# A change to a kernel

A Trainium2 kernel in Tile for eight cores. Each change is traced through the code before it is run; then its result is given, and at the end why.

## The inputs

From the reference program:

~~~python
D_MODEL = 1024
BATCH = 1
SEQ = 512
DEPTH = 1
DEC_BATCH = 1
DEC_SEQ = 512
PAST_LEN = 128
GRID_W = 64
POOL_WINDOWS = (2, 4, 8, 16)
POOL_GROUP = 128
POOL_WIDTH = POOL_GROUP * len(POOL_WINDOWS)
N_HEADS = 8
N_KV_HEADS = 2
HEAD_DIM = 64
Q_WIDTH = N_HEADS * HEAD_DIM
KV_WIDTH = N_KV_HEADS * HEAD_DIM
ROPE_THETA = 10000.0
Q_BLOCK = 128
IN_WIDTH = POOL_WIDTH + Q_WIDTH + 2 * KV_WIDTH + 2 * D_MODEL
N_KEYS = 128
N_EXPERTS = N_KEYS * N_KEYS
PEER_HEADS = 8
PEER_QDIM = 256
PEER_HALF = PEER_QDIM // 2
PEER_TOPK = 16
TOKEN_CHUNK = 128
EPS = 1e-6
kernel_name = "hybrid_pool_gqa_peer_encoder"
_drawn_inputs = setup_float32
def setup_float32(seed: int = 0) -> dict:
    key = jax.random.key(0)
    ks = jax.random.split(key, 17)
    f32 = jnp.float32
    nrm = lambda k, shape: jax.random.normal(k, shape, f32)
    return {
        "x_prompt": nrm(ks[0], (BATCH, SEQ, D_MODEL)),
        "x_sample": nrm(ks[1], (DEC_BATCH, DEC_SEQ, D_MODEL)),
        "g_mix": 1.0 + 0.05 * nrm(ks[2], (DEPTH, D_MODEL)),
        "w_in": nrm(ks[3], (DEPTH, D_MODEL, IN_WIDTH)) * D_MODEL ** -0.5,
        "pool_w": nrm(ks[4], (DEPTH, len(POOL_WINDOWS), POOL_GROUP, POOL_GROUP)) * POOL_GROUP ** -0.5,
        "pool_scale": 1.0 + 0.1 * nrm(ks[5], (DEPTH, POOL_WIDTH)),
        "q_norm": 1.0 + 0.05 * nrm(ks[6], (DEPTH, HEAD_DIM)),
        "k_norm": 1.0 + 0.05 * nrm(ks[7], (DEPTH, HEAD_DIM)),
        "w_pool_out": nrm(ks[8], (DEPTH, POOL_WIDTH, D_MODEL)) * POOL_WIDTH ** -0.5,
        "w_attn_out": nrm(ks[9], (DEPTH, Q_WIDTH, D_MODEL)) * Q_WIDTH ** -0.5,
        "w_out": nrm(ks[10], (DEPTH, D_MODEL, D_MODEL)) * D_MODEL ** -0.5,
        "g_ffn": 1.0 + 0.05 * nrm(ks[11], (DEPTH, D_MODEL)),
        "w_query": nrm(ks[12], (DEPTH, D_MODEL, PEER_HEADS * PEER_QDIM)) * D_MODEL ** -0.5,
        "sub_keys": nrm(ks[13], (DEPTH, PEER_HEADS, 2, N_KEYS, PEER_HALF)) * PEER_HALF ** -0.5,
        "expert_u": nrm(ks[14], (DEPTH, N_EXPERTS, D_MODEL)) * D_MODEL ** -0.5,
        "expert_v": nrm(ks[15], (DEPTH, N_EXPERTS, D_MODEL)) * 0.25,
        "g_final": 1.0 + 0.05 * nrm(ks[16], (D_MODEL,)),
    }
def setup_float32(seed=0):
    import zlib
    import numpy as np
    out = dict(_drawn_inputs(seed))
    spreads = {}
    factors = {'q_norm': 8.0, 'k_norm': 8.0}
    for name, (base, spread) in spreads.items():
        noise = np.random.default_rng([zlib.crc32(name.encode()), seed]).standard_normal(out[name].shape)
        drawn = base * np.exp(spread * noise) if base else spread * noise
        out[name] = __import__('jax').numpy.asarray(drawn.astype(out[name].dtype))
    for name, factor in factors.items():
        out[name] = (out[name] * factor).astype(out[name].dtype)
    return out
def setup_inputs():
    return {k: jnp.asarray(v).astype(jnp.bfloat16) for k, v in setup_float32(0).items()}
~~~

## The kernel

This version passes the check below. Parts that the changes do not touch are left out, as marked.

~~~python
import numpy as np
import concourse.bass as bass
from concourse import mybir
from concourse.masks import make_identity
F32 = mybir.dt.float32
BF = mybir.dt.bfloat16
I32 = mybir.dt.int32
A = mybir.AluOpType
ACT = mybir.ActivationFunctionType
AX = mybir.AxisListType
RG = [list(range(8))]
EPS = 1e-6
# ... lines 13 to 17 left out
def kernel(tc, ins, outs):
    import ml_dtypes
    nc = tc.nc
    pid = nc.sync.partition_id()
# ... lines 22 to 27 left out
    rope_np = np.stack([cos, sin], 1).reshape(4, 128, 2, 64).transpose(1, 2, 0, 3).astype(np.float32).copy()
    band = np.zeros((4, 512, 512), np.float64)
    tt = np.arange(512)
    for g, w in enumerate((2, 4, 8, 16)):
        lo = np.clip(tt - w // 2, 0, 512)
        hi = np.clip(tt + w - w // 2, 0, 512)
        for o in range(512):
            band[g, lo[o]:hi[o], o] += 1.0 / (hi[o] - lo[o])
            band[g, o, o] -= 1.0
    band_np = band.reshape(4, 4, 128, 512).transpose(0, 2, 1, 3).reshape(4, 128, 2048).astype(ml_dtypes.bfloat16)
    sel_np = np.zeros((8, 2), np.float32)
    sel_np[np.arange(8), np.arange(8) % 2] = 1.0
# ... lines 40 to 45 stand in the diff
    from contextlib import ExitStack
    with ExitStack() as es:
        main = es.enter_context(tc.sbuf_pool(name="main", bufs=1))
        psum = es.enter_context(tc.psum_pool(name="psum", bufs=1))
        def ps(shape, dt=F32, tag="mm", bufs=3):
            return psum.tile(shape, dt, tag=tag, bufs=bufs, name="ps_" + tag)
        def tp(shape, dt=BF):
            return psum.tile(shape, dt, tag="tp", bufs=2, name="ps_tp")
        def slot(tag, shape, name):
            return main.tile(shape, BF, tag=tag, bufs=1, name=name)
        ident = main.tile([128, 128], BF, name="ident")
# ... lines 57 to 59 left out
        mhalf = main.tile([128, 16], F32, name="mhalf")
        G.memset(mhalf[:], -0.5)
        ET = mybir.EngineType
        p1 = tc.sbuf_pool(name="p1", bufs=1)
        P1 = p1.__enter__()
        xo = main.tile([128, 1024], BF, name="xo")
        gs_nat = P1.tile([16, 128], BF, name="gs_nat")
        rope_t = P1.tile([128, 2, 4, 64], F32, name="rope_t")
        gqk = P1.tile([128, 2, 64], BF, name="gqk")
        wraw = P1.tile([128, 8, 320], BF, tag="g5", name="wraw")
        sel = P1.tile([128, 2], F32, name="sel")
        grp = pid // 4
        pg = pid // 2
        xn = []
        def load_x(u):
# ... lines 75 to 97 stand in the diff
        bandt = P1.tile([128, 4, 512], BF, tag="k4", name="bandt")
        pw = P1.tile([128, 128], BF, name="pw")
        pscb = P1.tile([128, 1], BF, name="pscb")
        wg = []
        for n in range(4):
            t = slot("u%d" % n, [128, 8, 512], "wg")
            SY.dma_start(out=t[:], in_=w_in[:, :, 1280 + n * 512:1280 + (n + 1) * 512])
            wg.append(t)
            if n == 0:
                SY.dma_start(out=bandt[:], in_=band_d[bass.ds(pg, 1)].squeeze(0).rearrange("p (t n) -> p t n", t=4))
                SY.dma_start(out=pw[:], in_=ins["pool_w"][0, bass.ds(pg, 1)].squeeze(0))
                SY.dma_start(out=pscb[:], in_=ins["pool_scale"][0, bass.ds(pg * 128, 128)].unsqueeze(1))
        un = {}
        def load_u(i):
            un[i] = main.tile([128, 1024], BF, tag="un", bufs=4, name="un")
            SY.dma_start(out=un[i][:], in_=ins["expert_u"][0, i * 128:(i + 1) * 128, :])
        wap = slot("sA", [128, 8, 1024], "wap")
        SY.dma_start(out=wap[:, 0:4], in_=ins["w_attn_out"][0].rearrange("(g d) n -> d g n", d=128))
        SY.dma_start(out=wap[:, 4:8], in_=ins["w_pool_out"][0].rearrange("(g d) n -> d g n", d=128))
        wout = slot("sB", [128, 8, 1024], "wout")
        SY.dma_start(out=wout[:], in_=ins["w_out"][0].rearrange("(k p) n -> p k n", p=128))
        for i in range(4):
            load_u(i)
        wq = []
        wq_v = ins["w_query"][0].rearrange("(k p) c -> p k c", p=128)
        mansched = tc.manual_schedule(engines={ET.PE, ET.DVE, ET.Activation})
        mansched.__enter__()
        for w in range(3):
            pt = ps([128, 8, 128], BF, tag="m1")
            for k in range(8):
# ... lines 128 to 134 stand in the diff
            pt = tp([128, 8, 128])
            for k in range(8):
                PE.transpose(pt[:, k, :], xn[u][:, k * 128:(k + 1) * 128], ident[:])
            return pt
        def x_evac(u, pt, eng):
            (V.tensor_copy if eng is V else S.copy)(xT[:, :, u * 128:(u + 1) * 128], pt[:])
        def x_square(u):
            sq = P1.tile([128, 1024], BF, tag="sq", bufs=1, name="sq")
# ... lines 143 to 153 stand in the diff
        wf = P1.tile([128, 8, 128], F32, tag="PT", bufs=1, name="wf")
        tabs = P1.tile([128, 2, 4, 2, 64], F32, name="tabs")
        gf = P1.tile([128, 2, 64], F32, name="gf")
        def zqk(s):
            zq = ps([128, 4, 128], tag="m1")
            yield zq
            for t in range(4):
                u = s * 4 + t
                for k in range(8):
                    PE.matmul(zq[:, t, :], lhsT=xT[:, k, u * 128:(u + 1) * 128], rhs=whi[:, k, 0:128], start=(k == 0), stop=False)
# ... lines 164 to 191 stand in the diff
                o = tabs[:, 1, :, cq, :].rearrange("p t (h b d) -> p t h b d", h=2, b=2)[:, :, :, ab, :]
                i0 = rope_t[:, 1].rearrange("p t (h b d) -> p t h b d", h=2, b=2)[:, :, :, ab, :]
# ... lines 194 to 216 stand in the diff
            t2 = P1.tile([128, 4, 128], F32, tag="t2", bufs=1, name="t2")
            t3 = P1.tile([128, 4, 128], F32, tag="xr", bufs=2, name="t3")
            nr = P1.tile([128, 3, 4, 2], F32, tag="nr", bufs=2, name="nr")
            S.activation(out=t3[:], in_=zq[:], func=ACT.Square, scale=0.125)
            V.tensor_tensor(out=t1[:], in0=zq[:], in1=tabs[:, 0].rearrange("p t c d -> p t (c d)"), op=A.mult)
            V.tensor_reduce(out=nr[:, 0].rearrange("p t c -> p (t c)"), in_=t3[:].rearrange("p t (c d) -> p (t c) d", c=2), axis=AX.X, op=A.add)
            V.scalar_tensor_tensor(out=nr[:, 1], in0=rx[:, 1, s * 4:s * 4 + 4].unsqueeze(2).to_broadcast([128, 4, 2]), scalar=EPS,
                                   in1=nr[:, 0], op0=A.mult, op1=A.add)
            G.tensor_tensor(out=nr[:, 2], in0=nr[:, 1], in1=mhalf[:, 0:8].rearrange("p (t c) -> p t c", c=2), op=A.pow)
            v5 = lambda ap: ap.rearrange("p t (c b d) -> p (t c) b d", c=4, b=2)
            for ab in range(2):
# ... lines 228 to 233 stand in the diff
            cat = P1.tile([128, 3, 4, 2, 64], BF, tag="cat", bufs=1, name="cat")
            kx = xr[:, :, 64:128].unsqueeze(2).to_broadcast([128, 4, 2, 64])
            S.copy(cat[:, 1], kx)
            S.copy(cat[:, 0, :, 0, :], xr[:, :, 0:64])
            return xr, cat, kx
        def rope_b(xr, cat, kx):
            V.tensor_tensor(out=cat[:, 2], in0=kx, in1=cat[:, 1], op=A.subtract)
            V.tensor_tensor(out=cat[:, 0, :, 1, :], in0=xr[:, :, 0:64], in1=cat[:, 0, :, 0, :], op=A.subtract)
        def rope_c(cat):
            qkT = P1.tile([128, 3, 512], BF, tag="qkT", bufs=2, name="qkT")
            for cq in (1, 2, 0):
# ... lines 245 to 251 stand in the diff
            for t in range(2):
                u = s * 4 + hf * 2 + t
# ... lines 254 to 267 stand in the diff
            sc = ps([128, 512])
            PE.matmul(sc[:], lhsT=qkTs[s][:, 0, t * 128:(t + 1) * 128], rhs=qkTs[s][:, 1, :], start=True, stop=False)
            PE.matmul(sc[:], lhsT=qkTs[s][:, 0, t * 128:(t + 1) * 128], rhs=qkTs[s][:, 2, :], start=False, stop=True)
            sm = P1.tile([128, 4], F32, tag="sm", bufs=3, name="sm")
            V.tensor_reduce(out=sm[:, 0:1], in_=sc[:], axis=AX.X, op=A.max, negate=True)
            pr = P1.tile([128, 512], BF, tag="pr", bufs=3, name="pr")
            S.activation(out=pr[:], in_=sc[:], func=ACT.Exp, bias=sm[:, 0:1], accum_out=sm[:, 1:2])
            sms[s, t], prs[s, t] = sm, pr
        def at_n(s, t):
            sm, pr = sms[s, t], prs[s, t]
            V.reciprocal(sm[:, 2:3], sm[:, 1:2])
            V.tensor_scalar(out=pr[:], in0=pr[:], scalar1=sm[:, 2:3], scalar2=None, op0=A.mult)
        def at_t(s, t):
            if t == 0:
                PTs[s] = P1.tile([128, 4, 512], BF, tag="PT", bufs=1, name="PT")
            pt = tp([128, 4, 128])
            for kc in range(4):
                PE.transpose(pt[:, kc, :], prs[s, t][:, kc * 128:(kc + 1) * 128], ident[:])
            (S.copy if t % 2 else V.tensor_copy)(PTs[s][:, :, t * 128:(t + 1) * 128], pt[:])
        def at_pv(s):
            po = ps([128, 512])
            for kc in range(4):
                PE.matmul(po[:], lhsT=vv[:, s * 4 + kc].rearrange("p a d -> p (a d)"), rhs=PTs[s][:, kc, :], start=(kc == 0), stop=(kc == 3))
            S.copy(send[:, :, s, :], po[:].rearrange("p (S c) -> p S c", S=8))
        rso = main.tile([128, 4], F32, name="rso")
        xoT = P1.tile([128, 8, 128], BF, name="xoT")
        tg = P1.tile([128, 4, 512], BF, tag="g5", name="tg")
        def own_a():
            sq = P1.tile([128, 1024], BF, tag="sq", bufs=1, name="sq")
            S.activation(out=sq[:], in_=xo[:], func=ACT.Square, scale=1.0 / 32, accum_out=rso[:, 0:1])
            pt = ps([128, 8, 128], BF, tag="m1")
            for k in range(8):
                PE.transpose(pt[:, k, :], xo[:, k * 128:(k + 1) * 128], ident[:])
            S.copy(xoT[:], pt[:])
            G.tensor_tensor(out=xoT[:], in0=xoT[:], in1=gcol[:, 0:8].unsqueeze(2).to_broadcast([128, 8, 128]), op=A.mult)
            V.tensor_scalar(out=rso[:, 1:2], in0=rso[:, 0:1], scalar1=EPS, scalar2=None, op0=A.add)
# ... lines 304 to 379 stand in the diff
                                                 remote_sem=cc.sems[0], rearrange="R p S c -> S p R c")
            cc.wait_inc(cc.sems[0], inc, acquire=[recv[:]])
        ut = [slot("u%d" % n, [128, 4, 1024], "ut") for n in range(4)]
        def transpose_u(i, eng):
            pt = ps([128, 8, 128], BF, tag="m1")
            for k in range(8):
                PE.transpose(pt[:, k, :], un[i][:, k * 128:(k + 1) * 128], ident[:])
            (V.tensor_copy if eng is V else S.copy)(ut[i // 4][:, i % 4, :], pt[:].rearrange("p k j -> p (k j)"))
        ra = P1.tile([128, 4, 128], BF, name="ra")
        rm = P1.tile([128, 4, 128], BF, name="rm")
        r4 = recv[:].rearrange("p (g b) j c -> p g b (j c)", b=2)
        V.tensor_copy(ra[0:64], r4[0:64, :, 0, 0:128])
        V.tensor_copy(ra[64:128], r4[64:128, :, 1, 0:128])
        S.copy(rm[:].rearrange("p g (b c) -> p g b c", b=2), r4[:, :, :, 128:192])
        mT = P1.tile([128, 8, 128], BF, tag="qkT", bufs=2, name="mT")
        pab = []
        for n in range(2):
            nsl = slice(n * 512, (n + 1) * 512)
            pa = ps([128, 512], tag="mm" if n == 0 else "m1")
            pb = ps([128, 512], tag="mm" if n == 0 else "m1")
            for g in range(4):
                PE.matmul(pa[:], lhsT=ra[:, g, :], rhs=wap[:, g, nsl], start=(g == 0), stop=(g == 3))
            for g in range(4):
                PE.matmul(pb[:], lhsT=rm[:, g, :], rhs=wap[:, 4 + g, nsl], start=(g == 0), stop=(g == 3))
            pab.append((pa, pb))
        x2 = main.tile([128, 1024], F32, name="x2")
        r2 = main.tile([128, 4], F32, name="r2")
        px = []
        for n in range(2):
            pa, pb = pab[n]
            mg = P1.tile([128, 512], BF, tag="mg", bufs=2, name="mg")
            m1 = P1.tile([128, 512], F32, tag="t1", bufs=1, name="m1")
# ... lines 412 to 415 left out
            pt = tp([128, 4, 128])
# ... lines 417 to 424 left out
        for n in range(2):
            nsl = slice(n * 512, (n + 1) * 512)
# ... lines 427 to 429 left out
        V.tensor_scalar(out=r2[:, 2:3], in0=r2[:, 0:1], scalar1=r2[:, 1:2], scalar2=EPS, op0=A.add, op1=A.add)
        G.tensor_tensor(out=r2[:, 3:4], in0=r2[:, 2:3], in1=mhalf[:, 0:1], op=A.pow)
# ... lines 432 to 434 left out
        for n in range(2):
            h2n = P1.tile([128, 512], BF, tag="mg", bufs=2, name="h2n")
            V.tensor_scalar(out=h2n[:], in0=x2[:, n * 512:(n + 1) * 512], scalar1=r2[:, 3:4], scalar2=None, op0=A.mult)
            pt = tp([128, 4, 128])
# ... lines 439 to 442 left out
        SY.dma_start(out=knat[:], in_=ins["sub_keys"][0].rearrange("h p k d -> k (h p) d"))
        for hf in range(2):
# ... lines 445 to 449 left out
        keysT = main.tile([128, 16, 128], BF, tag="ky", name="keysT")
        for b in range(2):
            pt = ps([128, 8, 128], BF, tag="m1")
# ... lines 453 to 457 left out
        with tc.collective(replica_groups=RG, shared_outs=[h2A[:]], sems=1) as cc:
            inc = cc.remote_dma_broadcast_einops(h2A[:].rearrange("p r k c -> p r (k c)"), h2T[:].rearrange("p k c -> p (k c)"),
                                                 remote_sem=cc.sems[0], repeat="R p c -> S p R c")
            cc.wait_inc(cc.sems[0], inc, acquire=[h2A[:]])
        P3 = es.enter_context(tc.sbuf_pool(name="p3", bufs=1, reuse_waits="tile"))
        qT = P3.tile([128, 16, 128], BF, tag="f4", name="qT")
        qn = P3.tile([128, 16, 128], BF, tag="qn", name="qn")
        sv = P3.tile([128, 16, 16], F32, name="sv")
        def q_mm(b):
            pq = ps([128, 512])
            for k in range(8):
                PE.matmul(pq[:], lhsT=h2T[:, k, :], rhs=wq[b // 2][:, k, (b % 2) * 512:(b % 2 + 1) * 512], start=(k == 0), stop=(k == 7))
            S.copy(qn[:, b * 4:b * 4 + 4, :].rearrange("p h d -> p (h d)"), pq[:])
        def q_t(b):
            pt = tp([128, 4, 128])
            for j in range(4):
                PE.transpose(pt[:, j, :], qn[:, b * 4 + j, :], ident[:])
            S.copy(qT[:, b * 4:b * 4 + 4, :], pt[:])
        def q_score(b):
            pq = ps([128, 4, 128])
            for j in range(4):
                hp = b * 4 + j
                PE.matmul(pq[:, j, :], lhsT=qT[:, hp, :], rhs=keysT[:, hp, :], start=True, stop=True)
            pk = P3.tile([128, 4, 128], F32, tag="pk", bufs=2, name="pk")
            V.scalar_tensor_tensor(out=pk[:].bitcast(I32), in0=pq[:].bitcast(I32), scalar=-128, in1=iota_k[:].unsqueeze(1).to_broadcast([128, 4, 128]),
                                   op0=A.bitwise_and, op1=A.bitwise_or)
            for j in range(4):
                hp = b * 4 + j
# ... lines 486 to 504 stand in the diff
            i, s = divmod(g, 2)
            if s == 0 and i + 4 < 16 and i + 4 >= 4:
                transpose_u(i + 4, S)
            pa = ps([128, 512], tag="m1")
# ... lines 509 to 520 stand in the diff
        svc = P3.tile([128, 2, 8, 16], F32, name="svc")
        for c in range(2):
            V.tensor_scalar(out=idx[:, c], in0=svv[:, :, c, :].bitcast(I32), scalar1=127, scalar2=(7 if c == 0 else 0),
                            op0=A.bitwise_and, op1=A.logical_shift_left)
            V.tensor_scalar(out=svc[:, c].bitcast(I32), in0=svv[:, :, c, :].bitcast(I32), scalar1=-128, scalar2=None, op0=A.bitwise_and)
            V.tensor_tensor(out=dd[:, c], in0=svc[:, c], in1=svc[:, c, :, 0:1].to_broadcast([128, 8, 16]), op=A.subtract)
        V.tensor_scalar(out=dd[:, 0], in0=dd[:, 0], scalar1=-1.0, scalar2=None, op0=A.add)
        cand = P3.tile([128, 8, 50], F32, name="cand")
        cij = P3.tile([128, 8, 50], I32, name="cij")
        off = 0
# ... lines 531 to 534 left out
        V.tensor_tensor(out=cand[:, :, 42:50], in0=dd[:, 0, :, 8:16], in1=dd[:, 1, :, 0:1].to_broadcast([128, 8, 8]), op=A.add)
        G.tensor_tensor(out=cij[:, :, 42:50], in0=idx[:, 0, :, 8:16], in1=idx[:, 1, :, 0:1].to_broadcast([128, 8, 8]), op=A.add)
        V.scalar_tensor_tensor(out=cand[:].bitcast(I32), in0=cand[:].bitcast(I32), scalar=-16384, in1=cij[:], op0=A.bitwise_and, op1=A.bitwise_or)
# ... lines 538 to 545 left out
        S.activation(out=ge[:], in_=ts[:], func=ACT.Exp, bias=one[:])
        gz = P3.tile([128, 2, 8], F32, name="gz")
        V.tensor_reduce(out=gz[:, 0, :], in_=ge[:], axis=AX.X, op=A.add)
        V.reciprocal(gz[:, 1, :], gz[:, 0, :])
        gij = P3.tile([128, 3, 128], BF, name="gij")
        V.tensor_tensor(out=gij[:, 2, :].rearrange("p (h k) -> p h k", h=8), in0=ge[:], in1=gz[:, 1, :].unsqueeze(2).to_broadcast([128, 8, 16]), op=A.mult)
        ij = P3.tile([128, 2, 128], I32, name="ij")
        tsi = ts[:].rearrange("p h k -> p (h k)").bitcast(I32)
        V.tensor_scalar(out=ij[:, 0, :], in0=tsi, scalar1=16383, scalar2=7, op0=A.bitwise_and, op1=A.logical_shift_right)
        V.tensor_scalar(out=ij[:, 1, :], in0=tsi, scalar1=127, scalar2=None, op0=A.bitwise_and)
        V.tensor_copy(gij[:, 0:2, :], ij[:])
        pt = tp([128, 3, 128])
# ... lines 558 to 561 left out
        NCH = 8
        iot = P3.tile([128, 128, NCH], BF, name="iot")
        G.iota(iot[:], [[1, 128], [0, NCH]], base=0, channel_multiplier=0, allow_small_or_imprecise_dtypes=True)
        Gs = [P3.tile([128, 8, 16, 64], BF, tag="w16b", bufs=2, name="Gs") for _ in range(2)]
        for s in range(2):
            for q in range(64 // NCH):
# ... lines 568 to 576 left out
                for e in range(NCH // 4):
# ... lines 578 to 580 left out
                    dst = Gs[s][:].rearrange("p S i c -> p (S i) c")[:, :, q * NCH + e * 4:q * NCH + e * 4 + 4]
                    src = pgt[:].rearrange("p c i -> p i c")
                    S.copy(dst, src)
            with tc.collective(replica_groups=RG, shared_outs=[Gr[s][:]], sems=1) as cc:
                inc = cc.remote_dma_broadcast_einops(Gr[s][:].rearrange("p r i c -> p r (i c)"), Gs[s][:].rearrange("p r i c -> p r (i c)"),
                                                     remote_sem=cc.sems[0], rearrange="R p S c -> S p R c")
                cc.wait_inc(cc.sems[0], inc, acquire=[Gr[s][:]])
        while mm1_next < 32:
            mm1(mm1_next)
            mm1_next += 1
        mansched.__exit__(None, None, None)
        vt = [slot("u%d" % n, [128, 4, 1024], "vt") for n in range(4)]
        for n in range(4):
            SY.dma_start(out=vt[n][:], in_=ins["expert_v"][0, n * 512:(n + 1) * 512, :].rearrange("(i j) n -> j i n", j=128))
        gfin = P3.tile([128, 1024], BF, name="gfin")
        SY.dma_start(out=gfin[:], in_=ins["g_final"][:].partition_broadcast(128))
        yall = main.tile([128, 8, 1024], BF, tag="x16", name="yall")
        acc = P3.tile([128, 1024], BF, tag="pk", bufs=2, name="acc")
# ... lines 599 to 620 stand in the diff
            gv = Gr[s][:].rearrange("p r i c -> p i r c")[:, :, :, q * 16:q * 16 + 16]
# ... lines 622 to 640 stand in the diff
                cc.wait_inc(cc.sems[0], inc, acquire=[dst])
            SY.dma_start(out=outs[s][0].rearrange("(r c) n -> c r n", r=8)[c0:c0 + cn], in_=dst)
        def new_part(nq):
            return P3.tile([128, nq, 1024], BF, tag="w16b", bufs=2, name="part")
# ... lines 645 to 652 stand in the diff
        mm2(0, 0, p0, 0)
        gated(0, 2)
        mm2(0, 1, p0, 1)
        gated(0, 3)
        mm2(0, 2, p0, 2)
# ... lines 658 to 683 stand in the diff
~~~

## The check

Each version is built for the chip and then run in the instruction-level simulator with its race detector on. The run must end, and the outputs must be finite and agree with the reference within bounds. A version can fail by a data race, a semaphore race, a deadlock, NaN or inf, wrong values, a read of memory that it has not written, or a refusal by the build. The simulator fills memory that was never written with NaN and refuses most reads of bytes that still belong to an earlier tile. Tile gives a tile its slot at its first write; tiles of one tag take their slots in the order in which the code first writes them, while other ready work may be reordered; a deadlock over slots is found when the kernel is built. The race detector takes semaphore waits and drains, with what follows from them, as order. Queue order serves between TensorE's matmuls and transposes, except in the row-tile case below; on another engine it does not order a compute instruction's write after an earlier compute instruction's read, whatever the distance. It also counts as data races, when nothing orders them, two engines on one PSUM bank and 32-partition quadrant, reads included; two matmuls from different row tiles of one tiling mode into one bank and quadrant; and two Pool instructions in which different Q7 cores both read or both write the same 16 partitions, the cores being counted from each operand's start partition. A wait on an engine's compute instruction covers its earlier compute instructions. Most reads of SBUF or PSUM bytes last written under another tensor's name are refused, padding included.

## Change 1, to the kernel above

~~~diff
--- before.py
+++ after.py
@@ -40,6 +40,7 @@
     rope_d = nc.inline_tensor(rope_np, name="ropetab")
     band_d = nc.inline_tensor(band_np, name="bandtab")
     sel_d = nc.inline_tensor(sel_np, name="seltab")
+    blk_d = nc.inline_tensor(np.kron(np.eye(16), np.ones((8, 8))).astype(np.float32), name="blktab")
     x_in = [ins["x_prompt"], ins["x_sample"]]
     w_in = ins["w_in"][0].rearrange("(k p) c -> p k c", p=128)
     V, S, G, PE, SY = nc.vector, nc.scalar, nc.gpsimd, nc.tensor, nc.sync
@@ -75,23 +76,21 @@
             t = P1.tile([128, 1024], BF, tag="xn", bufs=5, name="xn")
             SY.dma_start(out=t[:], in_=x_in[u // 4][0, (u % 4) * 128:(u % 4 + 1) * 128, :])
             xn.append(t)
-        load_x(0)
         SY.dma_start(out=gs_nat[0:8, :], in_=ins["g_mix"][0].rearrange("(k p) -> k p", p=128))
         SY.dma_start(out=gs_nat[8:16, :], in_=ins["g_ffn"][0].rearrange("(k p) -> k p", p=128))
+        load_x(0)
+        SY.dma_start(out=wraw[:, :, 0:64], in_=w_in[:, :, bass.ds(pid * 64 + 512, 64)])
+        SY.dma_start(out=wraw[:, :, 64:128], in_=w_in[:, :, bass.ds(grp * 64 + 1024, 64)])
         load_x(1)
         load_x(2)
-        SY.dma_start(out=wraw[:, :, 0:64], in_=w_in[:, :, bass.ds(pid * 64 + 512, 64)])
-        SY.dma_start(out=wraw[:, :, 64:128], in_=w_in[:, :, bass.ds(grp * 64 + 1024, 64)])
-        load_x(3)
         SY.dma_start(out=gqk[:, 0, :], in_=ins["q_norm"][0].partition_broadcast(128))
         SY.dma_start(out=gqk[:, 1, :], in_=ins["k_norm"][0].partition_broadcast(128))
         SY.dma_start(out=rope_t[:], in_=rope_d[:])
-        load_x(4)
+        load_x(3)
         SY.dma_start(out=wraw[:, :, 128:192], in_=w_in[:, :, bass.ds(grp * 64 + 1152, 64)])
-        load_x(5)
         SY.dma_start(out=wraw[:, :, 192:320], in_=w_in[:, :, bass.ds(pg * 128, 128)])
-        load_x(6)
-        load_x(7)
+        for u in range(4, 8):
+            load_x(u)
         SY.dma_start(out=sel[:], in_=sel_d[bass.ds(pid, 1), :].squeeze(0).partition_broadcast(128))
         SY.dma_start(out=xo[0:64, :], in_=x_in[0][0, bass.ds(pid * 64, 64), :])
         SY.dma_start(out=xo[64:128, :], in_=x_in[1][0, bass.ds(pid * 64, 64), :])
@@ -128,7 +127,7 @@
                 PE.transpose(pt[:, k, :], ident[:], ident[:])
         xT = main.tile([128, 8, 1024], BF, tag="x16", name="xT")
         rx = P1.tile([128, 4, 8], F32, name="rx")
-        vv = P1.tile([128, 8, 2, 64], BF, name="vv")
+        vv = P1.tile([128, 8, 2, 64], BF, tag="sqv", name="vv")
         psel = P1.tile([128, 4, 128], BF, name="psel")
         fl = lambda ap: ap.rearrange("p t c -> p (t c)")
         def x_transpose(u):
@@ -143,11 +142,7 @@
             S.activation(out=sq[:], in_=xn[u][:], func=ACT.Square, scale=1.0 / 32, accum_out=rx[:, 0, u:u + 1])
         def x_rms(s):
             sl = slice(s * 4, s * 4 + 4)
-            V.tensor_scalar(out=rx[:, 1, sl], in0=rx[:, 0, sl], scalar1=EPS, scalar2=None, op0=A.add)
             G.tensor_tensor(out=rx[:, 2, sl], in0=rx[:, 1, sl], in1=mhalf[:, 0:4], op=A.pow)
-        def x_sel(s):
-            sl = slice(s * 4, s * 4 + 4)
-            V.tensor_scalar(out=rx[:, 3, sl], in0=rx[:, 2, sl], scalar1=sel[:, s:s + 1], scalar2=None, op0=A.mult)
         gcol = main.tile([128, 16], F32, name="gcol")
         whi = P1.tile([128, 8, 320], BF, name="whi")
         wlo = P1.tile([128, 8, 128], BF, name="wlo")
@@ -164,28 +159,24 @@
                 for k in range(8):
                     PE.matmul(zq[:, t, :], lhsT=xT[:, k, u * 128:(u + 1) * 128], rhs=wlo[:, k, :], start=False, stop=(k == 7))
                 yield
+        def gated_weights():
+            V.tensor_tensor(out=wf[:], in0=wraw[:, :, 0:128], in1=gb(128), op=A.mult)
+            V.tensor_copy(whi[:, :, 0:128], wf[:])
+            V.tensor_tensor(out=wlo[:], in0=wf[:], in1=whi[:, :, 0:128], op=A.subtract)
+        gb = lambda n: gcol[:, 0:8].unsqueeze(2).to_broadcast([128, 8, n])
         pts = {}
-        pts[0] = x_transpose(0)
-        x_square(0)
         gpt = ps([128, 16], BF, tag="m1")
         PE.transpose(gpt[:], gs_nat[:], ident[0:16, 0:16])
         V.tensor_copy(gcol[:], gpt[:])
+        pts[0] = x_transpose(0)
+        x_square(0)
         x_evac(0, pts[0], V)
+        gated_weights()
         pts[1] = x_transpose(1)
-        x_evac(1, pts[1], V)
+        x_evac(1, pts[1], S)
         x_square(1)
-        pts[2] = x_transpose(2)
-        x_evac(2, pts[2], V)
-        x_square(2)
-        gb = lambda n: gcol[:, 0:8].unsqueeze(2).to_broadcast([128, 8, n])
-        V.tensor_tensor(out=wf[:], in0=wraw[:, :, 0:128], in1=gb(128), op=A.mult)
-        pts[3] = x_transpose(3)
-        x_evac(3, pts[3], S)
-        V.tensor_copy(whi[:, :, 0:128], wf[:])
-        V.tensor_tensor(out=wlo[:], in0=wf[:], in1=whi[:, :, 0:128], op=A.subtract)
-        x_square(3)
-        V.tensor_scalar(out=gf[:, 0, :], in0=gqk[:, 0, :], scalar1=0.125, scalar2=None, op0=A.mult)
-        V.tensor_copy(gf[:, 1, :], gqk[:, 1, :])
+        S.activation(out=gf[:, 0, :], in_=gqk[:, 0, :], func=ACT.Copy, scale=0.125)
+        S.copy(gf[:, 1, :], gqk[:, 1, :])
         for cq in range(2):
             G.tensor_tensor(out=tabs[:, 0, :, cq, :], in0=rope_t[:, 0], in1=gf[:, cq, :].unsqueeze(1).to_broadcast([128, 4, 64]), op=A.mult)
             for ab in range(2):
@@ -194,23 +185,27 @@
                 i1 = gf[:, cq, :].rearrange("p (h b d) -> p h b d", h=2, b=2)[:, :, 1 - ab, :].unsqueeze(1).to_broadcast([128, 4, 2, 16])
                 G.tensor_tensor(out=o, in0=i0, in1=i1, op=A.mult)
         G.tensor_tensor(out=whi[:, :, 128:320], in0=wraw[:, :, 128:320], in1=gb(192), op=A.mult)
-        pts[4] = x_transpose(4)
-        x_evac(4, pts[4], V)
+        pts[2] = x_transpose(2)
+        x_evac(2, pts[2], V)
+        x_square(2)
+        pts[3] = x_transpose(3)
+        x_evac(3, pts[3], V)
         z0g = zqk(0)
         zq0 = next(z0g)
         next(z0g)
+        pts[4] = x_transpose(4)
+        x_evac(4, pts[4], V)
         next(z0g)
         pts[5] = x_transpose(5)
         x_evac(5, pts[5], V)
-        x_square(4)
+        x_square(3)
         next(z0g)
         pts[6] = x_transpose(6)
         x_evac(6, pts[6], V)
-        x_square(5)
         next(z0g)
         pts[7] = x_transpose(7)
-        x_rms(0)
         x_evac(7, pts[7], V)
+        V.tensor_scalar(out=rx[:, 1, 0:4], in0=rx[:, 0, 0:4], scalar1=EPS, scalar2=None, op0=A.add)
         cats, qkTs = [], []
         def rope_a(s, zq):
             t1 = P1.tile([128, 4, 128], F32, tag="t1", bufs=1, name="t1")
@@ -228,6 +223,8 @@
                 V.tensor_tensor(out=v5(t2[:])[:, :, ab, :], in0=v5(zq[:])[:, :, 1 - ab, :],
                                 in1=v5(tabs[:, 1].rearrange("p t c d -> p t (c d)"))[:, :, ab, :], op=A.mult)
             V.tensor_tensor(out=t1[:], in0=t1[:], in1=t2[:], op=A.add)
+            return t1, nr
+        def rope_n(t1, nr):
             xr = P1.tile([128, 4, 128], F32, tag="xr", bufs=2, name="xr")
             V.tensor_tensor(out=xr[:].rearrange("p t (c d) -> p t c d", c=2), in0=t1[:].rearrange("p t (c d) -> p t c d", c=2),
                             in1=nr[:, 2].unsqueeze(3).to_broadcast([128, 4, 2, 64]), op=A.mult)
@@ -245,7 +242,7 @@
                 pt = tp([128, 4, 128])
                 for t in range(4):
                     PE.transpose(pt[:, t, :], cat[:, cq, t].rearrange("p a d -> p (a d)"), ident[:])
-                (S.copy if cq == 2 else V.tensor_copy)(qkT[:, cq, :], fl(pt[:]))
+                (V.tensor_copy if cq == 0 else S.copy)(qkT[:, cq, :], fl(pt[:]))
             return qkT
         def zv_mm(s, hf):
             zv = ps([128, 2, 192])
@@ -254,14 +251,18 @@
                 for k in range(8):
                     PE.matmul(zv[:, t, :], lhsT=xT[:, k, u * 128:(u + 1) * 128], rhs=whi[:, k, 128:320], start=(k == 0), stop=(k == 7))
             return zv
+        vps = [P1.tile([128, 4, 192], BF, name="vp%d" % s) for s in range(2)]
         def zv_evac(s, hf, zv):
             for t in range(2):
                 u = s * 4 + hf * 2 + t
-                S.activation(out=vv[:, u], in_=zv[:, t, 0:64].unsqueeze(1).to_broadcast([128, 2, 64]), func=ACT.Copy, scale=rx[:, 2, u:u + 1])
-                if s == 0:
-                    S.activation(out=psel[:, u, :], in_=zv[:, t, 64:192], func=ACT.Copy, scale=rx[:, 3, u:u + 1])
-                else:
-                    V.scalar_tensor_tensor(out=psel[:, u - 4, :], in0=zv[:, t, 64:192], scalar=rx[:, 3, u:u + 1], in1=psel[:, u - 4, :], op0=A.mult, op1=A.add)
+                S.activation(out=vps[s][:, hf * 2 + t, :], in_=zv[:, t, :], func=ACT.Copy, scale=rx[:, 2, u:u + 1])
+        def v_split(s):
+            G.tensor_copy(vv[:, s * 4:s * 4 + 4], vps[s][:, :, 0:64].unsqueeze(2).to_broadcast([128, 4, 2, 64]))
+            if s == 0:
+                G.tensor_scalar(out=psel[:], in0=vps[0][:, :, 64:192], scalar1=sel[:, 0:1], scalar2=None, op0=A.mult)
+            else:
+                G.tensor_scalar(out=vps[1][:, :, 64:192], in0=vps[1][:, :, 64:192], scalar1=sel[:, 1:2], scalar2=None, op0=A.mult)
+                G.tensor_tensor(out=psel[:], in0=psel[:], in1=vps[1][:, :, 64:192], op=A.add)
         send = P1.tile([128, 8, 3, 64], BF, name="send")
         PTs, sms, prs = {}, {}, {}
         def at_s(s, t):
@@ -304,76 +305,89 @@
             G.tensor_tensor(out=rso[:, 2:3], in0=rso[:, 1:2], in1=mhalf[:, 0:1], op=A.pow)
         def own_b():
             V.tensor_scalar(out=rso[:, 3:4], in0=rso[:, 2:3], scalar1=0.5, scalar2=None, op0=A.mult)
-        def gate_mm(n):
-            pz = ps([128, 512], tag="m1")
-            for k in range(8):
-                PE.matmul(pz[:], lhsT=xoT[:, k, :], rhs=wg[n][:, k, :], start=(k == 0), stop=(k == 7))
-            return pz
-        def gate_act(n, pz):
-            S.activation(out=tg[:, n, :], in_=pz[:], func=ACT.Tanh, scale=rso[:, 3:4])
+        pzs = {}
+        def gate_mm(n, hf):
+            if hf == 0:
+                pzs[n] = ps([128, 512], tag="m1")
+            for k in range(4 * hf, 4 * hf + 4):
+                PE.matmul(pzs[n][:], lhsT=xoT[:, k, :], rhs=wg[n][:, k, :], start=(k == 0), stop=(k == 7))
+        def gate_act(n):
+            S.activation(out=tg[:, n, :], in_=pzs[n][:], func=ACT.Tanh, scale=rso[:, 3:4])
         z1g = zqk(1)
         zq1 = next(z1g)
-        ra0 = rope_a(0, zq0)
-        x_square(6)
-        x_square(7)
+        tn0 = rope_a(0, zq0)
+        for u in range(4, 8):
+            x_square(u)
         for _ in range(4):
             next(z1g)
+        x_rms(0)
+        rc0 = rope_n(*tn0)
         zva = zv_mm(0, 0)
-        rope_b(*ra0)
-        x_sel(0)
+        rope_b(*rc0)
+        V.tensor_scalar(out=rx[:, 1, 4:8], in0=rx[:, 0, 4:8], scalar1=EPS, scalar2=None, op0=A.add)
+        tn1 = rope_a(1, zq1)
+        qkTs.append(rope_c(rc0[1]))
         x_rms(1)
+        zvb = zv_mm(0, 1)
+        at_s(0, 0)
         zv_evac(0, 0, zva)
-        qkTs.append(rope_c(ra0[1]))
-        ra1 = rope_a(1, zq1)
-        zvb = zv_mm(0, 1)
+        rc1 = rope_n(*tn1)
+        at_s(0, 1)
         zv_evac(0, 1, zvb)
-        at_s(0, 0)
-        at_s(0, 1)
-        rope_b(*ra1)
-        x_sel(1)
+        v_split(0)
+        rope_b(*rc1)
+        at_n(0, 0)
         zva = zv_mm(1, 0)
-        at_n(0, 0)
         at_t(0, 0)
         at_s(0, 2)
+        at_n(0, 1)
         zv_evac(1, 0, zva)
-        at_n(0, 1)
+        qkTs.append(rope_c(rc1[1]))
         at_t(0, 1)
         at_s(0, 3)
+        at_n(0, 2)
         zvb = zv_mm(1, 1)
+        at_t(0, 2)
         zv_evac(1, 1, zvb)
-        qkTs.append(rope_c(ra1[1]))
-        at_n(0, 2)
-        at_t(0, 2)
+        v_split(1)
         at_s(1, 0)
         at_n(0, 3)
+        own_a()
         at_t(0, 3)
         at_s(1, 1)
-        own_a()
+        at_n(1, 0)
+        at_pv(0)
+        gate_mm(0, 0)
+        at_t(1, 0)
+        at_s(1, 2)
+        at_n(1, 1)
+        gate_mm(0, 1)
         pp = ps([128, 512], tag="m1")
+        at_t(1, 1)
+        at_s(1, 3)
         for t in range(4):
             PE.matmul(pp[:], lhsT=psel[:, t, :], rhs=bandt[:, t, :], start=(t == 0), stop=(t == 3))
-        at_pv(0)
-        at_n(1, 0)
-        at_t(1, 0)
-        at_s(1, 2)
+        psc = P1.tile([128, 1], F32, name="psc")
+        V.tensor_copy(psc[:], pscb[:])
+        at_n(1, 2)
+        own_b()
         poolT = P1.tile([128, 512], BF, tag="mg", bufs=2, name="poolT")
         S.copy(poolT[:], pp[:])
-        at_n(1, 1)
-        at_t(1, 1)
-        at_s(1, 3)
-        psc = P1.tile([128, 1], F32, name="psc")
-        V.tensor_copy(psc[:], pscb[:])
+        at_t(1, 2)
+        at_n(1, 3)
         pm = ps([128, 512], tag="m1")
         PE.matmul(pm[:], lhsT=pw[:], rhs=poolT[:], start=True, stop=True)
-        at_n(1, 2)
-        at_t(1, 2)
         S.activation(out=send[:, :, 2, :], in_=pm[:].rearrange("p (S c) -> p S c", S=8), func=ACT.Copy, scale=psc[:])
-        at_n(1, 3)
         at_t(1, 3)
+        gate_mm(1, 0)
         at_pv(1)
-        own_b()
-        for n in range(4):
-            gate_act(n, gate_mm(n))
+        gate_act(0)
+        gate_mm(1, 1)
+        gate_act(1)
+        for n in (2, 3):
+            gate_mm(n, 0)
+            gate_mm(n, 1)
+            gate_act(n)
         recv = P1.tile([128, 8, 3, 64], BF, name="recv")
         with tc.collective(replica_groups=RG, shared_outs=[recv[:]], sems=1) as cc:
             inc = cc.remote_dma_broadcast_einops(recv[:].rearrange("p r j c -> p r (j c)"), send[:].rearrange("p r j c -> p r (j c)"),
@@ -486,19 +500,6 @@
                 V.max(out=sv[:, hp, 0:8], in_=pk[:, j, :])
                 V.match_replace(out=pk[:, j, :], in_to_replace=sv[:, hp, 0:8], in_values=pk[:, j, :], imm_value=NEG)
                 V.max(out=sv[:, hp, 8:16], in_=pk[:, j, :])
-        q_mm(0)
-        q_mm(1)
-        q_t(0)
-        q_score(0)
-        q_mm(2)
-        q_t(1)
-        q_score(1)
-        q_mm(3)
-        q_t(2)
-        q_score(2)
-        q_t(3)
-        q_score(3)
-        mansched.__exit__(None, None, None)
         hid = [slot("sA", [128, 16, 512], "hid"), slot("sB", [128, 16, 512], "hid")]
         Gr = [slot("sC%d" % s, [128, 8, 16, 64], "Gr") for s in range(2)]
         def mm1(g):
@@ -509,12 +510,26 @@
             for k in range(8):
                 PE.matmul(pa[:], lhsT=ut[i // 4][:, i % 4, k * 128:(k + 1) * 128], rhs=h2A[:, :, k, s * 64:s * 64 + 64], start=(k == 0), stop=(k == 7))
             S.activation(out=hid[s][:, i, :], in_=pa[:], func=ACT.Gelu)
+        q_mm(0)
+        q_mm(1)
+        q_t(0)
+        q_mm(2)
+        q_score(0)
+        q_t(1)
+        q_mm(3)
+        q_score(1)
+        q_t(2)
+        mm1(0)
+        q_score(2)
+        q_t(3)
+        mm1(1)
+        q_score(3)
+        mansched.__exit__(None, None, None)
         mansched = tc.manual_schedule(engines={ET.PE, ET.Activation})
         mansched.__enter__()
-        mm1_next = 0
-        for _ in range(10):
-            mm1(mm1_next)
-            mm1_next += 1
+        for g in range(2, 9):
+            mm1(g)
+        mm1_next = 9
         svv = sv[:].rearrange("p (h c) a -> p h c a", c=2)
         idx = P3.tile([128, 2, 8, 16], I32, name="idx")
         dd = P3.tile([128, 2, 8, 16], F32, name="dd")
@@ -599,22 +614,35 @@
         yn = P3.tile([128, 1024], BF, tag="pk", bufs=2, name="yn")
         x3 = P3.tile([128, 1024], F32, tag="f4", name="x3")
         r3 = P3.tile([128, 4], F32, name="r3")
-        accl = main.tile([16, 1024], BF, tag="un", bufs=4, name="accl")
-        ynl = main.tile([16, 1024], BF, tag="un", bufs=4, name="ynl")
-        x3l = P3.tile([16, 1024], F32, tag="qn", name="x3l")
-        x2l = main.tile([16, 1024], F32, tag="ky", name="x2l")
-        r3l = P3.tile([16, 4], F32, name="r3l")
+        accl = main.tile([128, 128], BF, tag="un", bufs=4, name="accl")
+        ynl = main.tile([128, 128], BF, tag="un", bufs=4, name="ynl")
+        x3l = P3.tile([128, 128], F32, tag="qn", name="x3l")
+        x2l = main.tile([128, 128], F32, tag="ky", name="x2l")
+        r3l = P3.tile([128, 4], F32, name="r3l")
+        gl = P3.tile([128, 128], BF, name="gl")
         SY.dma_start(out=x2l[:], in_=x2[112:128, :])
-        def finish_rows(hs, X2, ACC, X3, R3, YN):
+        SY.dma_start(out=gl[:], in_=ins["g_final"][:].partition_broadcast(16))
+        blk = P3.tile([128, 128], F32, name="blk")
+        SY.dma_start(out=blk[:], in_=blk_d[:])
+        def finish_rows(hs):
             for n in range(2):
                 nsl = slice(n * 512, (n + 1) * 512)
-                V.tensor_tensor(out=X3[hs, nsl], in0=X2[hs, nsl], in1=ACC[hs, nsl], op=A.add)
-                S.activation(out=YN[hs, nsl], in_=X3[hs, nsl], func=ACT.Square, scale=1.0 / 32, accum_out=R3[hs, n:n + 1])
-            V.tensor_tensor(out=X3[hs, :], in0=X3[hs, :], in1=gfin[hs, :], op=A.mult)
-            V.tensor_scalar(out=R3[hs, 2:3], in0=R3[hs, 0:1], scalar1=R3[hs, 1:2], scalar2=EPS, op0=A.add, op1=A.add)
-            G.tensor_tensor(out=R3[hs, 3:4], in0=R3[hs, 2:3], in1=mhalf[hs, 0:1], op=A.pow)
-            V.tensor_scalar(out=YN[hs, 0:512], in0=X3[hs, 0:512], scalar1=R3[hs, 3:4], scalar2=None, op0=A.mult)
-            S.activation(out=YN[hs, 512:1024], in_=X3[hs, 512:1024], func=ACT.Copy, scale=R3[hs, 3:4])
+                V.tensor_tensor(out=x3[hs, nsl], in0=x2[hs, nsl], in1=acc[hs, nsl], op=A.add)
+                S.activation(out=yn[hs, nsl], in_=x3[hs, nsl], func=ACT.Square, scale=1.0 / 32, accum_out=r3[hs, n:n + 1])
+            V.tensor_tensor(out=x3[hs, :], in0=x3[hs, :], in1=gfin[hs, :], op=A.mult)
+            V.tensor_scalar(out=r3[hs, 2:3], in0=r3[hs, 0:1], scalar1=r3[hs, 1:2], scalar2=EPS, op0=A.add, op1=A.add)
+            G.tensor_tensor(out=r3[hs, 3:4], in0=r3[hs, 2:3], in1=mhalf[hs, 0:1], op=A.pow)
+            V.tensor_scalar(out=yn[hs, 0:512], in0=x3[hs, 0:512], scalar1=r3[hs, 3:4], scalar2=None, op0=A.mult)
+            S.activation(out=yn[hs, 512:1024], in_=x3[hs, 512:1024], func=ACT.Copy, scale=r3[hs, 3:4])
+        def finish_last():
+            V.tensor_tensor(out=x3l[:], in0=x2l[:], in1=accl[:], op=A.add)
+            S.activation(out=ynl[:], in_=x3l[:], func=ACT.Square, scale=1.0 / 32, accum_out=r3l[:, 0:1])
+            V.tensor_tensor(out=x3l[:], in0=x3l[:], in1=gl[:], op=A.mult)
+            pr_ = ps([128, 1])
+            PE.matmul(pr_[:], lhsT=blk[:], rhs=r3l[:, 0:1], start=True, stop=True)
+            V.tensor_scalar(out=r3l[:, 2:3], in0=pr_[:], scalar1=EPS, scalar2=None, op0=A.add)
+            G.tensor_tensor(out=r3l[:, 3:4], in0=r3l[:, 2:3], in1=mhalf[:, 0:1], op=A.pow)
+            V.tensor_scalar(out=ynl[:], in0=x3l[:], scalar1=r3l[:, 3:4], scalar2=None, op0=A.mult)
         hgs, parts = {}, {}
         def gated(s, q):
             hv = hid[s][:].rearrange("p i (r c) -> p i r c", r=8)[:, :, :, q * 16:q * 16 + 16]
@@ -622,19 +650,21 @@
             hg = P3.tile([128, 16, 8, 16], BF, tag="o4", bufs=2, name="hg")
             V.tensor_tensor(out=hg[:], in0=hv, in1=gv, op=A.mult)
             hgs[s, q] = hg
-        def mm2(s, q, part, t):
-            for n in range(2):
-                po = ps([128, 512], tag="m1")
-                for i in range(16):
-                    PE.matmul(po[:], lhsT=hgs[s, q][:, i, :, :].rearrange("p r c -> p (r c)"), rhs=vt[i // 4][:, i % 4, n * 512:(n + 1) * 512], start=(i == 0), stop=(i == 15))
-                if n == 0:
-                    S.copy(part[:, t, n * 512:(n + 1) * 512], po[:])
-                else:
-                    V.tensor_copy(part[:, t, n * 512:(n + 1) * 512], po[:])
-        def reduce_rows(part, dst):
-            with tc.collective(replica_groups=RG, shared_outs=[dst], shared_ins=[part[:]], sems=1) as cc:
-                inc = cc.remote_dma_broadcast_einops(dst, part[:], remote_sem=cc.sems[0], reduce="R (S c) t n -> S (t c) n", op=A.add)
-                cc.wait_inc(cc.sems[0], inc, acquire=[dst], acquire_for_writing=[part[:]])
+        def mm2(s, q, part, t, mid=None):
+            po = [ps([128, 512], tag="m1"), ps([128, 512])]
+            order = [(n, i) for n in range(2) for i in range(16)]
+            if (s, q) == (0, 0):
+                order = [(n, i) for i0 in (0, 12) for n in range(2) for i in range(i0, 12 if i0 == 0 else 16)]
+            for n, i in order:
+                PE.matmul(po[n][:], lhsT=hgs[s, q][:, i, :, :].rearrange("p r c -> p (r c)"), rhs=vt[i // 4][:, i % 4, n * 512:(n + 1) * 512], start=(i == 0), stop=(i == 15))
+            S.copy(part[:, t, 0:512], po[0][:])
+            if mid is not None:
+                mid()
+            V.tensor_copy(part[:, t, 512:1024], po[1][:])
+        def reduce_rows(part, dst, pat="R (S c) t n -> S (t c) n"):
+            with tc.collective(replica_groups=RG, shared_outs=[dst], shared_ins=[part], sems=1) as cc:
+                inc = cc.remote_dma_broadcast_einops(dst, part, remote_sem=cc.sems[0], reduce=pat, op=A.add)
+                cc.wait_inc(cc.sems[0], inc, acquire=[dst], acquire_for_writing=[part])
         def share(src, dst, s, c0, cn):
             with tc.collective(replica_groups=RG, shared_outs=[dst], sems=1) as cc:
                 inc = cc.remote_dma_broadcast_einops(dst, src, remote_sem=cc.sems[0], repeat="R p n -> S p R n")
@@ -645,8 +675,6 @@
         mansched = tc.manual_schedule(engines={ET.PE, ET.DVE, ET.Activation, ET.Pool, ET.SP})
         mansched.__enter__()
         h0, h1, h2 = slice(0, 64), slice(64, 96), slice(96, 112)
-        hl = slice(0, 16)
-        big = (x2, acc, x3, r3, yn)
         gated(0, 0)
         gated(0, 1)
         p0 = new_part(4)
@@ -658,26 +686,30 @@
         gated(1, 0)
         mm2(0, 3, p0, 3)
         gated(1, 1)
-        reduce_rows(p0, acc[h0, :])
+        reduce_rows(p0[:], acc[h0, :])
         p1_ = new_part(2)
         mm2(1, 0, p1_, 0)
         gated(1, 2)
-        finish_rows(h0, *big)
+        finish_rows(h0)
         share(yn[h0, :], yall[h0], 0, 0, 64)
         mm2(1, 1, p1_, 1)
         gated(1, 3)
-        reduce_rows(p1_, acc[h1, :])
+        reduce_rows(p1_[:], acc[h1, :])
+        y1 = slot("sA", [128, 8, 1024], "y1")
+        y2 = slot("sC0", [128, 8, 1024], "y2")
         p2 = new_part(1)
-        mm2(1, 2, p2, 0)
-        finish_rows(h1, *big)
-        share(yn[h1, :], yall[h1], 1, 0, 32)
-        reduce_rows(p2, acc[h2, :])
+        mm2(1, 2, p2, 0, mid=lambda: finish_rows(h1))
+        share(yn[h1, :], y1[h1], 1, 0, 32)
+        reduce_rows(p2[:], acc[h2, :])
         p3 = new_part(1)
-        mm2(1, 3, p3, 0)
-        yl = P3.tile([16, 8, 1024], BF, tag="w16b", bufs=2, name="yl")
-        finish_rows(h2, *big)
-        reduce_rows(p3, accl[hl, :])
-        share(yn[h2, :], yall[h2], 1, 32, 16)
-        finish_rows(hl, x2l, accl, x3l, r3l, ynl)
-        share(ynl[hl, :], yl[hl], 1, 48, 16)
+        mm2(1, 3, p3, 0, mid=lambda: finish_rows(h2))
+        reduce_rows(p3[:, 0, :].rearrange("p (b n) -> p b n", b=8), accl[:], pat="R (S c) b n -> S (c b) n")
+        share(yn[h2, :], y2[h2], 1, 32, 16)
+        finish_last()
+        yl = main.tile([128, 8, 128], BF, tag="un", bufs=4, name="yl")
+        with tc.collective(replica_groups=RG, shared_outs=[yl[:]], sems=1) as cc:
+            inc = cc.remote_dma_broadcast_einops(yl[:], ynl[:], remote_sem=cc.sems[0], repeat="R p n -> S p R n")
+            cc.wait_inc(cc.sems[0], inc, acquire=[yl[:]])
+        ov = outs[1][0].rearrange("(r c) (b n) -> c b r n", r=8, b=8)
+        SY.dma_start(out=ov[48:64], in_=yl[:])
         mansched.__exit__(None, None, None)
~~~

### Trace

1. Hunks in order.
- blk_d: 128x128 F32 inline table.
- Load order: gs_nat, x0, wraw 0:128 early; x4..x7 last (tag xn, 5 slots).
- vv gets tag "sqv".
- x_rms loses its V add; x_sel removed.
- gated_weights: gcol, wf, whi, wlo written earlier; gf moves to ScalarE; transposes resequenced.
- rope_a split into rope_a and rope_n (t1, nr, xr, cat).
- rope_c evacuation engines swapped.
- zv_evac writes vps; v_split on Pool writes vv and psel.
- gate_mm split into halves (m1 banks); attention resequenced.
- mm1(0), mm1(1) moved among q_score; later mm1 runs 2 to 8, next is 9.
- Tail: accl, ynl, x3l, x2l become [128,128]; gl, blk new; finish_last; mm2 uses an m1 and an mm bank plus `mid`; y1 in sA, y2 in sC0, yl in un.

2. Loads. Five xn slots hold x0..x4, so load_x(5), (6), (7) wait for xn[0], xn[1], xn[2]. Can one of those releases need a DMA queued behind them? xn[0] needs x_transpose(0) and x_square(0). xn[2] needs x_square(2), which follows the gf copies on ScalarE; they read gqk, loaded earlier. VectorE's gated_weights needs gs_nat and `wraw[:, :, 64:128]`, also earlier. No cycle. The lambda `gb` is bound before `gated_weights()` is called.

3. rx. `rx[:, 1, 0:4]` is written after x_square(0), (1), (2), (3) have all been issued; rope_a(0) reads it afterwards. `rx[:, 1, 4:8]` follows x_square(4..7) and precedes rope_a(1). rx[:, 2] comes from x_rms(0) before zv_evac(0, 0) and x_rms(1) before zv_evac(1, 0). rx[:, 3] has no printed reader left.

4. zqk(0). The first next allocates zq0, then four nexts do t = 0, 1, 2, 3, needing xT blocks 0..3; `x_evac(3, pts[3], V)` precedes the first. zqk(1) needs blocks 4..7, evacuated by pts[7]. Groups within the bank are sequential, so each start harms no open group.

5. rope split. t1 has one slot: rope_n(0), its last reader, stands before rope_a(1). cat has one slot: rope_c(rc0[1]) stands before rope_n(*tn1). The xr tag has two slots: t3_0, xr0, t3_1, xr1 are written in that order; t3_1 needs t3_0, read in rope_a(0), and xr1 needs xr0, whose last reads are in rope_b(*rc0), or t3_1. All those readers are earlier in code.

6. Attention slots. pr and sm have three each. The fourth, at_s(0, 3), needs (0,0), used last in at_t(0, 0), earlier. at_s(1, 0) needs (0,1), at_s(1, 1) needs (0,2), at_s(1, 2) needs (0,3), at_s(1, 3) needs (1,0); each at_t is earlier. PTs[1] is first written in at_t(1, 0), after at_pv(0) has read PTs[0]. qkTs[1] is appended before at_s(1, 0).

7. PSUM tag mm, three slots: zva, zvb, sc(0,0) are live together; at_s(0, 1) needs one back, and both the Exp of (0,0) and zv_evac(0, 0) are already issued. The rest never hold more. Tag tp: every pt is evacuated straight after its transposes.

8. PSUM tag m1: pzs[0] stays live from gate_mm(0, 0) to gate_act(0). Does gate_mm(1, 0) wait for pzs[0]? Strict rotation would put pzs[1] on its slot: warmups 0, 1, 2, gpt 0, zq0 1, zq1 2, own 0, pzs[0] 1, pp 2, pm 0, pzs[1] 1. gate_act(0) follows at_pv(1), which follows gate_mm(1, 0) on TensorE, so that would be a cycle. But the slots come from a free pool, not by rotation. pp is read by `S.copy(poolT[:], pp[:])` and pm by the send activation, both before gate_mm(1, 0), so two slots are free. The cycle does not form.

9. v_split. vps rows are all written, t = 0 and 1 for both hf, before v_split(s). Pool operands are SBUF only and start at partition 0, so each core keeps its own partitions. psel = vp0·sel0 + vp1·sel1, sel being 0 or 1: one term is exact, the other zero. If both vp tiles shared a slot, vp1's first write would follow v_split(0), the last reader of vp0. at_pv(0) comes after v_split(0), pp's matmuls after v_split(1). The growth is 3072 B; a total cannot be formed with pools left out.

10. q part. mm1(0) on TensorE now stands before q_score(2) and waits for h2A. Every core's h2T is made before its q work, so no core's broadcast depends on q_score. hid first writes take sA and sB, whose wap and wout readers are earlier. mm1 indices run 0, 1, 2..8, 9 onward, none skipped or doubled in print.

11. mm2. For (0,0) the order is n0 i0..11, n1 i0..11, n0 i12..15, n1 i12..15: two open groups, but in two tiles, hence two banks; one start each at i = 0. The other calls run n0 then n1. mid=finish_rows(h1) waits on acc[h1], fed by p1_, which mm2(1, 1) finished on all cores. mid=finish_rows(h2) likewise needs only p2. No core's contribution waits on a later one.

12. y1, y2. y1 takes sA, 8·1024·2 = 16384 B, like hid[0] (16·512·2); y2 takes sC0, like Gr[0]. Their readers, gated(0, 0..3), precede both shares. Only the written rows h1, h2 go out.

13. The last rows. p3[:, 0, :] viewed (b n) goes by "R (S c) b n -> S (c b) n": partition c·8+b. x2l takes x2[112:128, :], 16·1024 = 128·128 elements in row order, the same placement; gl repeats g 16 times, partition c·8+b getting g[128b:128b+128]. Are unequal DMA shapes refused? Element counts and order agree; the Trainium skill does not say they must match dimension by dimension. On output, ov is c b r n and yl is (c b) r n: rows 64r+48+c, correct.

14. finish_last. Square with scale 1/32 gives partial means in r3l[:, 0:1]; blk sums each block of eight rows, so the matmul gives the full mean in every one. Operands are F32 SBUF, output PSUM, read by VectorE with one PSUM input. Then EPS, pow, scale. The tag un slot is 2048 B and yl needs 8·128·2 = 2048 B; accl, ynl, yl are first written in code order.

15. Pool cores in the tail. h2's pow reads mhalf[96:112] on core 0, finish_last's pow reads those partitions on core 6. Ordered? VectorE's yn[h2] scale waits for the h2 pow; later VectorE writes r3l[:, 2:3], which the last pow waits on. That chain orders them.

16. Weighing. No fault followed from the printed lines. The riskiest new access is pzs[0] held across pp, pm and pzs[1]; the free-pool allocation with pp and pm already drained closes it. What stays open is the reshaping DMAs and the unsummed space. The forecast is a pass.

Verdict before the run: it passes the check (chance of passing: 77 in 100).

### Result

The version was refused by the build.

~~~text
ValueError: Not enough space for pool "p1" with 77.75 kb per partition, max_allocated=0 in MemoryType.SB. There was 74.875 kb per partition left
Pool allocated at kernel.py:84
~~~

## Trying a fix

The build cannot place pool "p1": it asks for 77.75 kb per partition and 74.875 kb are left, 2.875 kb too much. The line that set it off is `vps = [P1.tile([128, 4, 192], BF, name="vp%d" % s) for s in range(2)]`. Each tile takes 4·192·2 = 1536 B, so two names cost 3 kb, and without them the pool would ask for 74.75 kb. The new tag "sqv" of `vv` saves nothing, because no other printed tile carries it. A repair has to free at least 2944 B. One slot for both `vps` tiles frees 1536 B; every read of the first stands in v_split(0), before zv_evac(1, 0). `vv` is 8·2·64·2 = 2048 B, exactly an "xn" slot, and is first written after all x tiles were transposed and squared. Both are needed: together they free 3584 B.

~~~diff
--- before.py
+++ after.py
@@ -128,5 +128,5 @@
         xT = main.tile([128, 8, 1024], BF, tag="x16", name="xT")
         rx = P1.tile([128, 4, 8], F32, name="rx")
-        vv = P1.tile([128, 8, 2, 64], BF, tag="sqv", name="vv")
+        vv = P1.tile([128, 8, 2, 64], BF, tag="xn", bufs=5, name="vv")
         psel = P1.tile([128, 4, 128], BF, name="psel")
         fl = lambda ap: ap.rearrange("p t c -> p (t c)")
@@ -252,5 +252,5 @@
                     PE.matmul(zv[:, t, :], lhsT=xT[:, k, u * 128:(u + 1) * 128], rhs=whi[:, k, 128:320], start=(k == 0), stop=(k == 7))
             return zv
-        vps = [P1.tile([128, 4, 192], BF, name="vp%d" % s) for s in range(2)]
+        vps = [P1.tile([128, 4, 192], BF, tag="vp", bufs=1, name="vp%d" % s) for s in range(2)]
         def zv_evac(s, hf, zv):
             for t in range(2):
~~~

The pool falls to 77.75 - 3.5 = 74.25 kb, under 74.875. The new slot waits point backwards: `vv` waits for an x tile whose transpose and square are issued before v_split(0), and the second `vps` tile waits for v_split(0), which needs only the earlier evacuations and `sel`. No cycle follows. The refusal may have hidden others: pool p3 grows by 768 B through `gl` and `blk`, and the DMAs with unequal shapes in the tail are untried. A pass is likelier than not. Chance of passing: 77 in 100.

The patched version passed the check.

The run confirms that `p1` now fits and that the new slot waits close no cycle in the build and the simulator; it was not run on a chip. The patch cures the fault. It gives up an overlap: zv_evac(1, 0) now waits for v_split(0) to read the first `vps` tile. The forecast's "which needs only the earlier evacuations and `sel`" is false: v_split(0) also writes `vv`, so it waits for an "xn" slot too.

## Why change 1 failed

The deciding rule comes from the message: a pool's slots, each tag at its largest tile times `bufs`, must fit in the space left. The printed P1 tags, with small tiles rounded up to 32 B, sum to 79616 B. Before the change nothing but a margin of 128 B protected these lines. `y1`, `y2`, `yl` and `accl` reuse tags of `main` no larger than before, and `gl` and `blk` belong to `p3`.

On a chip. The build refuses this version, so no program exists and nothing reaches a chip.

The trace in hindsight. Step 9 went wrong: "The growth is 3072 B; a total cannot be formed with pools left out." The growth was right, but the printed P1 tiles give the whole `p1` total. The printed main tiles (four u slots of 8192 B; sA, sB, sC0, sC1 of 16384 B each; x16; un; ky; `x2`; `xo` and the small ones) come to 133568 B. From the roughly 208 KiB, 212992 B, that the Trainium skill's SBUF page calls usable, this leaves at most 79424 B, already below what `p1` asks for. `h2T` and `iota_k`, whose uses are printed, can only lower it.

Step 9 also left open whether the two vp tiles share a slot; the total in the message fits two separate slots. Its order for a shared slot, with v_split(0) before vp1's first write, is what the patched version relies on.

Step 16 then gave a pass while naming "the unsummed space" as open. Step 1's "rope_c evacuation engines swapped" is also inexact, though it has no part in the refusal: only `cq` 1 moves, from VectorE to ScalarE, while `cq` 2 stays on ScalarE and `cq` 0 on VectorE. The patched version's pass shows that the check accepts the reshaping DMAs of step 13.

To carry over. When a change adds untagged tiles to a pool of a nearly full kernel, sum that pool by tag (largest tile times `bufs`, small tiles rounded up) and the pools open beside it before closing the space question, even for 3 KiB of growth.
